# A change to a kernel

A Trainium2 kernel in raw Bass. Each change is traced through the code before it is run; then its result is given, and at the end why.

## The inputs

From the reference program:

~~~python
D_MODEL = 2048
BATCH = 1
SEQ = 256
DEPTH = 2
N_A_LAYERS = DEPTH // 2
N_B_LAYERS = DEPTH - N_A_LAYERS
RWKV_HEAD = 64
RWKV_HEADS = D_MODEL // RWKV_HEAD
D_DECAY_LORA = max(32, int(round(1.8 * D_MODEL ** 0.5 / 32)) * 32)
D_AAA_LORA = max(32, int(round(1.8 * D_MODEL ** 0.5 / 32)) * 32)
D_GATE_LORA = max(32, int(round(0.6 * D_MODEL ** 0.8 / 32)) * 32)
GN_EPS = 64e-5
MOBA_HEAD_DIM = 128
MOBA_HEADS = D_MODEL // MOBA_HEAD_DIM
MOBA_BLOCK = 256
MOBA_TOPK = 3
MOBA_Q_CHUNK = 32
NEG = -1e30
D_FF = ((8 * D_MODEL // 3 + 255) // 256) * 256
ALPHA = (2 * DEPTH) ** 0.25
BETA = (8 * DEPTH) ** -0.25
LN_EPS = 1e-5
kernel_name = "yoco_rwkv7_moba_deepnorm"
_drawn_inputs = setup_inputs
def setup_inputs(seed: int = 0) -> dict:
    key = jax.random.key(seed)
    ks = iter(jax.random.split(key, 40))
    f32 = jnp.float32
    D, F, H, N = D_MODEL, D_FF, RWKV_HEADS, RWKV_HEAD
    A, Bn = N_A_LAYERS, N_B_LAYERS
    HD = MOBA_HEADS * MOBA_HEAD_DIM
    def dense(shape, fan_in, scale=1.0):
        return jax.random.normal(next(ks), shape, f32) * (scale * fan_in ** -0.5)
    def noise(shape, s):
        return jax.random.normal(next(ks), shape, f32) * s
    ratio = jnp.arange(D, dtype=f32) / (D - 1)
    w0_base = -6.0 + 5.0 * ratio ** 0.85 + 0.5
    return {
        "x": jax.random.normal(next(ks), (BATCH, SEQ, D), f32),
        "a_mix": jax.random.uniform(next(ks), (A, 6, D), f32, 0.1, 0.9),
        "a_w_r": dense((A, D, D), D),
        "a_w_k": dense((A, D, D), D),
        "a_w_v": dense((A, D, D), D),
        "a_w_o": dense((A, D, D), D, BETA),
        "a_w0": w0_base[None, :] + noise((A, D), 0.1),
        "a_w1": dense((A, D, D_DECAY_LORA), D, 0.1),
        "a_w2": dense((A, D_DECAY_LORA, D), D_DECAY_LORA, 0.1),
        "a_a0": noise((A, D), 0.1),
        "a_a1": dense((A, D, D_AAA_LORA), D, 0.1),
        "a_a2": dense((A, D_AAA_LORA, D), D_AAA_LORA, 0.1),
        "a_g1": dense((A, D, D_GATE_LORA), D),
        "a_g2": dense((A, D_GATE_LORA, D), D_GATE_LORA),
        "a_k_k": 0.85 + noise((A, D), 0.02),
        "a_k_a": 1.0 + noise((A, D), 0.02),
        "a_r_k": -0.04 + noise((A, H, N), 0.02),
        "a_lnx_w": 1.0 + noise((A, D), 0.02),
        "a_lnx_b": noise((A, D), 0.02),
        "kv_w_k": dense((D, HD), D),
        "kv_w_v": dense((D, HD), D),
        "b_w_q": dense((Bn, D, HD), D),
        "b_w_o": dense((Bn, HD, D), HD, BETA),
        "ffn_w_gate": dense((DEPTH, D, F), D),
        "ffn_w_up": dense((DEPTH, D, F), D),
        "ffn_w_down": dense((DEPTH, F, D), F, BETA),
        "ln1_w": 1.0 + noise((DEPTH, D), 0.02),
        "ln1_b": noise((DEPTH, D), 0.02),
        "ln2_w": 1.0 + noise((DEPTH, D), 0.02),
        "ln2_b": noise((DEPTH, D), 0.02),
    }
def setup_inputs(seed=0):
    import zlib
    import numpy as np
    out = dict(_drawn_inputs(seed))
    spreads = {}
    factors = {'a_w1': 8.0,
     'a_w2': 8.0,
     'a_a0': 5.771,
     'a_a1': 8.0,
     'a_a2': 8.0,
     'a_k_k': 8.0,
     'a_k_a': 8.0,
     'a_r_k': 7.811,
     'a_lnx_w': 8.0,
     'a_lnx_b': 8.0}
    for name, (base, spread) in spreads.items():
        noise = np.random.default_rng([zlib.crc32(name.encode()), seed]).standard_normal(out[name].shape)
        drawn = base * np.exp(spread * noise) if base else spread * noise
        out[name] = __import__('jax').numpy.asarray(drawn.astype(out[name].dtype))
    for name, factor in factors.items():
        out[name] = (out[name] * factor).astype(out[name].dtype)
    return out
~~~

## The kernel

This version passes the check below. Parts that the changes do not touch are left out, as marked.

~~~python
from contextlib import ExitStack
import numpy as np
import concourse.bass as bass
from concourse import mybir
F32 = mybir.dt.float32
F32R = mybir.dt.float32r
ALU = mybir.AluOpType
ACT = mybir.ActivationFunctionType
AX = mybir.AxisListType
P = 128
D = 2048
T = 256
TT = T // P
KT = D // P
NB = 512
NJ = D // NB
FF = 5632
FT = FF // P
# ... lines 19 to 25 stand in the diff
CJ = KT // KC
CF = FT // KC
LR = 96
LG = 256
HD = 64
CHUNK = 64
PAIRS = D // P
GROUPS = PAIRS // 2
EARLY = GROUPS // 2
LATE = GROUPS - EARLY
TURNS = [("value", 4), ("value", 5), ("gate", 0), ("gate", 1), ("value", 6), ("value", 7)] + [("gate", g) for g in range(2, GROUPS)]
UNITS = {"value": KT * TT, "gate": 2 * TT}
SOME = {"sums": 2, "state1": 1, "inner3": 1, "outer3": 1, "outer4": 2, "inner5": 3, "outer5": 4}
FILL = (
    {"inner1": 3, "outer1": 2, "inner2": 2, "state1": 3, "inner3": 2, "outer3": 3, "outer4": 2, "inner5": 3, "outer5": 4},
    SOME,
    {"sums": 2, "state1": 1, "inner3": 1, "outer3": 1, "outer4": 1, "inner5": 4, "outer5": 4},
    SOME,
    SOME,
    {"sums": 2, "state1": 1, "inner3": 1, "outer3": 3, "outer4": 2, "inner5": 3, "outer5": 4},
    {"sums": 4, "state1": 4, "inner3": 2, "outer3": 3, "outer4": 4, "inner5": 3, "outer5": 4},
    {"inner1": 4, "sums": 2, "state1": 2, "inner3": 4, "outer3": 2, "inner4": 2, "outer4": 2, "inner5": 2},
)
WHOLE = 4
ZOUT = [(0, ch) for ch in range(WHOLE, 7)] + [(1, ch) for ch in range(7)] + [(0, 7), (1, 7)]
ZMADE = {4: 1, 5: 2, 6: 3, 0: 4, 1: 5, 2: 6, 3: 7, 7: 8}
STEPS = 8
KEPT = 4
OUT = [(0, ch) for ch in range(5)] + [(1, 0), (0, 5)] + [(1, ch) for ch in range(1, 6)] + [(0, 6), (0, 7), (1, 6), (1, 7)]
LEVELS = 6
RING2 = KT // 2
LORA_BANKS = (4, 2, 6)
XPIECES = (0, 2, 4, 6, 8, 12, 16)
NX = len(XPIECES) - 1
PIECES = (0, 2, 4, 8, 12, 16)
NP = len(PIECES) - 1
HEADS = 16
DEPTH = 2
ALPHA = float((2 * DEPTH) ** 0.25)
LN_EPS = 1e-5
GN_EPS = 64e-5
NEG = -1e30
SCALE = float(P) ** -0.5
DECAY = float(np.exp(-0.5))
C_ID, C_TI, C_IND, C_I64, C_LM, C_AR, C_CAP = np.cumsum(
    [0, P, P, 2, CHUNK, LEVELS * CHUNK, 2 * CHUNK]).tolist()
C_END = C_CAP + 3 * P
def constants():
    i = np.arange(P)
    s, t = i[:, None], i[None, :]
    same = s // CHUNK == t // CHUNK
    c = np.zeros((P, C_END), np.float32)
    c[:, C_ID:C_ID + P] = s == t
    c[:, C_TI:C_TI + P] = np.where(same & (s <= t), -DECAY, 0)
    c[:, C_IND:C_IND + 2] = np.where(s // CHUNK == np.arange(2)[None, :], -DECAY, 0)
    s, t = i[:, None] % CHUNK, np.arange(CHUNK)[None, :]
    c[:, C_I64:C_I64 + CHUNK] = s == t
    for l in range(LEVELS):
        m = 2 ** l
        a, b = (s, t) if l else (t, s)
        c[:, C_LM + l * CHUNK:C_LM + (l + 1) * CHUNK] = (s == t) | ((a // (2 * m) == b // (2 * m)) & (a // m % 2 == 1) & (b // m % 2 == 0))
    c[:, C_AR:C_AR + CHUNK] = s < t
    c[:, C_AR + CHUNK:C_AR + 2 * CHUNK] = s <= t
    s, t = i[:, None], i[None, :]
    cap = np.where(t <= s, 3e38, NEG / SCALE)
    c[:, C_CAP:C_CAP + P] = cap
    c[:, C_CAP + P:C_CAP + 2 * P] = 3e38
    c[:, C_CAP + 2 * P:C_CAP + 3 * P] = cap
    return c
PH = {}
_c = _j = 0
for _name, _jobs, _per in (("proj", 10, CJ), ("wo", NJ, CJ), ("up0", 2 * FB, CJ), ("down0", NJ, CF), ("kvq", 12, CJ),
                           ("ao", NJ, CJ), ("up1", 2 * FB, CJ), ("down1", NJ, CF)):
    assert _c % RING == 0 and _j % 2 == 0
    PH[_name] = (_c, _j)
    _c += _jobs * _per - (WHOLE if _name == "wo" else 0)
    _j += _jobs
CHUNKS = _c
LANDED = {PH[n][0] + RING + e: e for n in ("up0", "kvq", "up1") for e in range(PLAIN)}
class Count:
    def __init__(self, sem):
        self.sem, self.base, self.n = sem, 0, 0
    def up(self, ins):
        ins.then_inc(self.sem, 1)
# ... lines 110 to 119 left out
def trunk(nc, x, rows, rwkv_rows, lora, w, consts, ln_rows, y):
    with ExitStack() as ctx:
# ... lines 122 to 136 left out
        raw = sb("raw", [P, RING, KC, NB])
        with ExitStack() as early:
            rec2 = sb("rec2", [P, 8192], stack=early)
        whi = sb("whi", [P, RING, KC, NB], F32R)
# ... lines 141 to 203 left out
        XT = [tmp(place, 2, 4 * CHUNK) for place in ("rec2", "a2t")]
# ... lines 205 to 218 left out
        rawf = raw[:].rearrange("p s k n -> p s (k n)").rearrange("p s (k n) -> p s k n", k=FK)
        H = carve(common, 0, TT, D)
# ... lines 221 to 225 left out
        land = carve(big, 88 * KB, PLAIN, KC, NB)
# ... lines 227 to 239 left out
        raw_landed = [sem(f"raw_landed{s}") for s in range(RING)]
        hi_done, split_done, chunk_used = sem("hi_done"), sem("split_done"), sem("chunk_used")
# ... lines 242 to 276 left out
        xhat_done, ln_tr, ln_aff, ln_hi, h_done = (sem(n) for n in ("xhat_done", "ln_tr", "ln_aff", "ln_hi", "h_done"))
# ... lines 278 to 283 left out
        def _(sp):
            def chunk(c, s, src):
                if not isinstance(c, int) or c >= RING:
                    sp.wait_ge(split_done, c - (RING - 1))
                sp.dma_start(raw[:, s], src.rearrange("(k p) n -> p k n", p=P)).then_inc(raw_landed[s], 16)
# ... lines 289 to 293 left out
            def stream_first(c0, m, done):
                for ch in range(CJ):
                    rows = m[ch * KC * P:(ch + 1) * KC * P, 0:NB]
                    if c0 + ch in LANDED:
                        s = ch % RING
                        sp.wait_ge(raw_landed[s], (c0 // RING + 1) * 16)
                        sp.wait_ge(chunk_used, done)
                        sp.dma_start(land[:, ch - RING], rows.rearrange("(k p) n -> p k n", p=P)).then_inc(raw_landed[s], 16)
                    else:
                        chunk(c0 + ch, ch % RING, rows)
            def stream_next(c0, m, cs):
                for ch in range(CJ):
                    rows = m[ch * KC * P:(ch + 1) * KC * P, cs]
                    if ch < PLAIN:
                        sp.wait_ge(chunk_used, c0 - CJ + ch + 1)
                        sp.wait_ge(raw_landed[ch], ((c0 + ch) // RING) * 16)
                        sp.dma_start(raw[:, ch], rows.rearrange("(k p) n -> p k n", p=P)).then_inc(raw_landed[ch], 16)
# ... lines 311 to 340 left out
            for n in range(LATE * KT // FK):
                if n == RING:
                    sp.wait_ge(chunk_used, PH["wo"][0])
# ... lines 344 to 347 left out
                if n < RING:
                    sp.wait_ge(split_done, PH["wo"][0] - RING + n + 1)
# ... lines 350 to 354 left out
            for g in range(WHOLE):
                sp.wait_ge(fill_used, LATE * KT // FK - RING + g + 1)
                sp.dma_start(raw[:, g], w["o"][g * KC * P:(g + 1) * KC * P, 0:NB].rearrange("(k p) n -> p k n", p=P)).then_inc(fill_landed[g], 16)
# ... lines 358 to 386 left out
        def _(pool):
# ... lines 388 to 423 left out
            def then(k, ins):
                pstep.up(ins)
# ... lines 426 to 456 left out
            pool.wait_ge(chunk_used, PH["wo"][0])
# ... lines 458 to 480 left out
            pool.wait_ge(chunk_used, PH["wo"][0] + RING)
# ... lines 482 to 495 left out
            load_wb(1, chunk_used, PH["kvq"][0])
# ... lines 497 to 501 left out
            pool.wait_ge(chunk_used, PH["down1"][0])
# ... lines 503 to 508 left out
        def _(pe):
            mm, tr = nc.tensor.matmul, nc.tensor.transpose
            def chunk(c, ch, parity, kt, hi, lo):
                s = (ch + (CF * parity if kt == FT else 0)) % RING
                pe.wait_ge(split_done, c + (ch + 1))
                for k2 in range(KC):
                    k = ch * KC + k2
                    for t in range(TT):
                        o, tok = ps[:, 2 * parity + t, :], slice(t * P, (t + 1) * P)
                        mm(o, hi[:, k, tok], whi[:, s, k2, :], start=(k == 0), stop=False)
                        mm(o, hi[:, k, tok], wlo[:, s, k2, :], start=False, stop=False)
                        last = mm(o, lo[:, k, tok], whi[:, s, k2, :], start=False, stop=(k == kt - 1))
                last.then_inc(chunk_used, 1)
# ... lines 522 to 525 left out
            def last_job(c, u, kt, hi, lo):
                per = kt // KC
                kept = 2 * RING if c + per == CHUNKS else RING
# ... lines 529 to 531 left out
                for t in range(TT):
                    tok = slice(t * P, (t + 1) * P)
                    for ch in range(per - kept, per):
                        s = (ch + (CF if kt == FT else 0)) % RING
                        wh, wl = (held_hi[ch - per + kept], held_lo[ch - per + kept]) if ch < per - RING else (whi[:, s], wlo[:, s])
                        if t == 0:
                            pe.wait_ge(split_done, c + ch + 1)
# ... lines 539 to 543 left out
                        if t == 1:
                            last.then_inc(chunk_used, 1)
# ... lines 546 to 805 left out
            def out_parts(n):
                for _ in range(n):
# ... lines 808 to 811 left out
                    last = mm(ps[:, t, :], zf[:, KC * g + k2, t * P:(t + 1) * P], raw[:, g, k2, :], start=(g == 0 and k2 == 0), stop=False)
# ... lines 813 to 862 left out
                else:
                    z_turned(1, 6)
                inner(s, 5)
                between("inner5")
                if more:
                    products(s + 1, 1)
                else:
                    z_turned(2, 5)
                outer(s, 5)
                between("outer5")
                if more:
                    values(s + 1)
            for n in range(3):
                c, j = n * NJ * CJ, n * NJ
                first_job(c, j // 2, act_ready, n * (KT // KC))
                if n == 2:
                    pe.wait_ge(masks_in, 16)
                    decays(0)
                if n == 0:
                    pe.wait_ge(lora2_copied, 2 * NJ)
                job(c + CJ, j // 2, 1, KT, ahi, alo)
                if n < 2:
                    jobs(c + 2 * CJ, j + 2, NJ - 2, KT, ahi, alo)
            for b in range(2):
                pe.wait_ge(bank_free[b], 6)
            transposes_of(0)
            fill(6)
            for a in range(2):
                products(0, a)
            fill(7)
            values(0)
            fill(7)
            decays(1)
            for s in range(GROUPS):
                slot(s)
            pe.wait_ge(zt_kept, 1)
            z_turned(3, 4)
            pe.wait_ge(zt_kept, 3)
            solutions(GROUPS - 1)
            out_parts(2)
            z_turned(4, 2)
            pe.wait_ge(zt_kept, 4)
            for a in (1, 0):
                chunks_of(GROUPS - 1, a)
            out_parts(2)
            state(GROUPS - 1, 1, lambda: out_parts(1))
            pe.wait_ge(gate_kept, GROUPS)
            z_turned(5, 3)
            out_parts(1)
            state(GROUPS - 1, 2)
            out_parts(2)
            state(GROUPS - 1, 3)
            out_parts(4)
            for q in lq:
                pe.wait_ge(q["y_set"], GROUPS)
            z_turned(6, 6)
            out_parts(4)
            c, j = PH["wo"]
            def z_chunk(e):
                b, ch = ZOUT[e]
                if ch == 0:
                    pe.wait_ge(bank_free[b], j // 2 + 1)
                pe.wait_ge(z_tr_done, ZMADE[ch])
                pe.wait_ge(split_done, c + e + 1)
                for k2 in range(KC):
                    k = ch * KC + k2
                    for t in range(TT):
                        o, tok, s = ps[:, 2 * b + t, :], slice(t * P, (t + 1) * P), e % RING
                        mm(o, ahi[:, k, tok], whi[:, s, k2, :], start=(b == 1 and k == 0), stop=False)
                        mm(o, ahi[:, k, tok], wlo[:, s, k2, :], start=False, stop=False)
                        last = mm(o, alo[:, k, tok], whi[:, s, k2, :], start=False, stop=(k == KT - 1))
                last.then_inc(chunk_used, 1)
            for e in range(len(ZOUT)):
                z_chunk(e)
                if e == 8:
                    z_turned(GROUPS - 1, 5)
            last_two(c + len(ZOUT), j + 2, KT, ahi, alo)
            def normed_job(n, name):
                c, j = PH[name]
# ... lines 942 to 955 stand in the diff
                        last = mm(ps[:, t, :], hF[:, k, tok], raw[:, ch, k2, :], start=(k == 0), stop=False)
                    if t:
                        last.then_inc(chunk_used, 1)
                for b in range(NJ):
                    turned(0, b)
                pe.wait_ge(bank_free[0], j // 2 + 1)
                for ch in range(PLAIN):
                    plain(0, ch)
                for b in range(NJ):
                    turned(1, b)
                for ch in range(PLAIN):
                    plain(1, ch)
                for ch in range(PLAIN, CJ):
                    pe.wait_ge(ln_hi, n * CJ + ch - PLAIN + 1)
                    chunk(c, ch, 0, KT, ahi, alo)
                pe.wait_ge(ln_hi, (n + 1) * CJ)
                job(c + CJ, j // 2, 1, KT, ahi, alo)
            def ffn(layer):
                c0, j0 = PH[f"up{layer}"]
                u0 = layer * FB
                def h_transposes(i):
                    pe.wait_ge(bank_free[1], i + (j0 // 2 + 2 - u0))
                    for f in range(4):
                        for t in range(TT):
                            last = tr(ps[:, 4 + f // 2, (f % 2) * T + t * P:(f % 2) * T + (t + 1) * P], gtmp[:, t, f * P:(f + 1) * P], ident[:])
                    last.then_inc(h_tr, 1)
                normed_job(2 * layer, f"up{layer}")
                with pe.Fori(0, FB - 1) as i:
                    job(i * (2 * CJ) + (c0 + 2 * CJ), i + (j0 // 2 + 1), 0, KT, ahi, alo)
                    h_transposes(i + u0)
                    job(i * (2 * CJ) + (c0 + 3 * CJ), i + (j0 // 2 + 1), 1, KT, ahi, alo)
                    pe.wait_ge(hlo_done, i + (u0 + 1))
                c, j = PH[f"down{layer}"]
                pe.wait_ge(hlo_done, u0 + FB - 1)
                pe.wait_ge(bank_free[0], j // 2 + 1)
                for ch in range(CF):
                    if ch == CF - KC:
                        pe.wait_ge(hlo_done, u0 + FB)
                    chunk(c, ch, 0, FT, hThi, hTlo)
                    if ch == 1:
                        h_transposes(u0 + FB - 1)
                job(c + CF, j // 2, 1, FT, hThi, hTlo)
                last_two(c + 2 * CF, j + 2, FT, hThi, hTlo)
            ffn(0)
            normed_job(1, "kvq")
            jobs(PH["kvq"][0] + 2 * CJ, PH["kvq"][1] + 2, 6, KT, ahi, alo)
            c, j = PH["kvq"][0] + 2 * NJ * CJ, PH["kvq"][1] + 2 * NJ
            job(c, j // 2, 0, KT, ahi, alo)
            def heads_tr(i):
                pe.wait_ge(bank_free[i // 2 % 2], (j + i // 2) // 2 + 2)
                if i >= 2:
                    pe.wait_ge(pt_set, i - 1)
                for h in range(2):
                    hs = slice((2 * i + h) * P, (2 * i + h + 1) * P)
                    for n in range(4):
                        last = tr(ps[:, 4 + h, n * P:(n + 1) * P], (Qn, Kn)[n // 2][:, n % 2, hs], ident[:])
                last.then_inc(qk_tr, 1)
            def scores(i):
                pe.wait_ge(qkt_set, i + 1)
                if i >= 2:
                    pe.wait_ge(o_kept if i - 2 < KEPT else olo_set, i - 1)
                qkt = QKT[i % 2]
                for h in range(2):
                    mm(ps[:, 6 + h, 0:P], qkt[:, h, 0:P], qkt[:, h, 2 * P:3 * P], start=True, stop=True)
                    last = mm(ps[:, 6 + h, P:3 * P], qkt[:, h, P:2 * P], qkt[:, h, 2 * P:4 * P], start=True, stop=True)
                last.then_inc(s_made, 1)
            def probs_tr(i):
                pe.wait_ge(p_normed, i + 1)
                if i + 1 < STEPS:
                    pe.wait_ge(qkt_set, i + 2)
                for h in range(2):
                    for n in range(3):
                        last = tr(ps[:, 4 + h, n * P:(n + 1) * P], Sm[i % 2][:, h, n * P:(n + 1) * P], ident[:])
                last.then_inc(pt_made, 1)
            def heads_out(i):
                pe.wait_ge(pt_set, i + 1)
                if i + 1 < STEPS:
                    pe.wait_ge(s_read, i + 2)
                else:
# ... lines 1035 to 1041 left out
            def out_chunk(e):
# ... lines 1043 to 1046 left out
                pe.wait_ge(split_done, PH["ao"][0] + e + 1)
                for k2 in range(KC):
                    k = ch * KC + k2
                    for t in range(TT):
                        o, tok, s = ps[:, 2 * b + t, :], slice(t * P, (t + 1) * P), e % RING
                        mm(o, ahi[:, k, tok], whi[:, s, k2, :], start=(k == 0), stop=False)
                        mm(o, ahi[:, k, tok], wlo[:, s, k2, :], start=False, stop=False)
                        last = mm(o, alo[:, k, tok], whi[:, s, k2, :], start=False, stop=(k == KT - 1))
                last.then_inc(chunk_used, 1)
# ... lines 1056 to 1091 left out
        def _(act):
            A = nc.scalar.activation
            def split_hi(c, u, n):
                for ch in range(n):
                    s = (c + ch if isinstance(c, int) else ch) % RING
                    act.wait_ge(raw_landed[s], ((c + ch) // RING + 1 if isinstance(c, int) else u + ch // RING + 1) * 16)
                    src = raw[:, s]
                    if isinstance(c, int) and c + ch in LANDED:
                        src = land[:, LANDED[c + ch]]
                        act.wait_ge(chunk_used, c + ch - LANDED[c + ch] - RING)
                    elif not isinstance(c, int) or c + ch >= RING:
                        act.wait_ge(chunk_used, c + (ch - RING + 1))
                    nc.scalar.copy(whi[:, s], src).then_inc(hi_done, 1)
# ... lines 1105 to 1135 left out
            def project(c0, n, dst, col=0):
                with act.Fori(0, n // 2) as i:
                    for b in range(2):
                        split_hi(i * (2 * CJ) + (c0 + b * CJ + RING), i * (2 * CJ // RING) + (c0 + b * CJ + RING) // RING, CJ)
                        act.wait_ge(chunk_used, i * (2 * CJ) + (c0 + (b + 1) * CJ))
# ... lines 1141 to 1152 left out
            def evacuate(c0, b, dst):
                act.wait_ge(chunk_used, c0 + (b + 1) * CJ)
# ... lines 1155 to 1255 left out
                    outer(s, 1, lambda: (keep_gate(3), solutions(s - 1, 0)))
                else:
                    outer(s, 1, (lambda: solutions(s - 1, 0)) if s else None)
                if s and more:
                    own_decays(s + 1)
                outer(s, 2)
                if s == 7:
                    keep_gate(4)
                    keep_gate(5)
                if s in (0, 5):
                    keep({0: 4, 5: 6}[s])
                outer(s, 3)
                if s:
                    outputs(s - 1)
                if s == 7:
                    keep_gate(6)
                if more:
                    turned(s + 1, 0)
                outer(s, 4)
                if s == 7:
                    for g, bank in ((0, 4), (1, 6), (2, 5)):
                        keep_zt(g, bank)
                if s == 2:
                    keep(5)
                if more:
                    turned(s + 1, 1)
                if s == 6:
                    keep(7)
                if s == 2:
                    keep_gate(0)
                outer(s, 5)
                if more:
                    first(s + 1)
                if s in (2, 6):
                    keep_gate({2: 1, 6: 2}[s])
                if more:
                    for a in (1, 0):
                        value_part(s + 1, a)
                if s:
                    squares(s - 1)
                if s + 2 < GROUPS:
                    decays(s + 2)
            keep_zt(3, 4)
            for a in (1, 0):
                solutions(GROUPS - 1, a)
            keep_gate(GROUPS - 1)
            outputs(GROUPS - 1)
            c = PH["wo"][0]
            def z_hi(g, src):
                k = slice(g * KC, (g + 1) * KC)
                if g >= WHOLE:
                    act.wait_ge(z_tr, g + 1)
                nc.scalar.copy(ahi[:, k], src).then_inc(zhi_done, 1)
            def z_bank(bank):
                return ps[:, bank, :].rearrange("p (k t) -> p k t", k=KC)
            z_hi(4, z_bank(2))
            z_hi(5, z_bank(3))
            split_hi(c, 0, 1)
            split_hi(c + 1, 0, 1)
            squares(GROUPS - 1)
            z_hi(6, z_bank(6))
            split_hi(c + 2, 0, 1)
            for g in range(WHOLE):
                z_hi(g, zf[:, KC * g:KC * (g + 1)])
            split_hi(c + 3, 0, 10)
            z_hi(7, z_bank(5))
            split_hi(c + 13, 0, len(ZOUT) + (NJ - 2) * CJ - 13)
            def quiet_jobs(c0, n, kt):
                per = kt // KC
                with act.Fori(0, n // 2 - 1) as i:
                    split_hi(i * (2 * per) + (c0 + RING), i * (2 * per // RING) + (c0 + RING) // RING, 2 * per)
                c = c0 + (n - 2) * per + RING
                split_hi(c, c // RING, 2 * per - RING)
            def norm_affine(n, c0):
                def affine(t):
                    for b in range(NJ):
                        act.wait_ge(ln_tr, (n * TT + t) * NJ + b + 1)
                        for k2 in range(4):
                            k = 4 * b + k2
# ... lines 1335 to 1343 stand in the diff
                nc.scalar.copy(whi[:, PLAIN], raw[:, PLAIN]).then_inc(hi_done, 1)
                affine(1)
            def held_out():
                act.wait_ge(bank_free[0], (PH["down1"][1] + NJ - 2) // 2 + 2)
                for ch in range(CHUNKS - 2 * RING, CHUNKS):
                    s, late = ch % RING, ch >= CHUNKS - RING
                    act.wait_ge(raw_landed[s], (ch // RING + 1) * 16)
                    if late:
                        act.wait_ge(chunk_used, ch - 2 * RING + 1)
                    nc.scalar.copy(whi[:, s] if late else held_hi[ch - CHUNKS + 2 * RING], raw[:, s]).then_inc(hi_done, 1)
            def ffn(layer):
                c0, _ = PH[f"up{layer}"]
                u0 = layer * FB
                def hidden_hi(i, f0):
                    act.wait_ge(h_tr, i + 1)
                    A(hThi[:, f0, :], ps[:, 4:6, :].rearrange("p a (k t) -> p (a k) t", k=2), ACT.Copy).then_inc(hhi_done, 1)
                split_hi(c0 + RING, c0 // RING + 1, CJ)
                act.wait_ge(chunk_used, c0 + CJ)
                A(gtmp, ps[:, 0:2, :], ACT.Silu).then_inc(bank_free[0], 1)
                split_hi(c0 + RING + CJ, c0 // RING + 1 + CJ // RING, CJ)
                act.wait_ge(h_done, (1 if layer == 0 else 3) * TT)
                with act.Fori(0, FB - 1) as i:
                    c = i * (2 * CJ) + (c0 + 2 * CJ)
                    u = i * (2 * CJ // RING) + (c0 + 2 * CJ) // RING
                    split_hi(c + RING, u + 1, CJ)
                    act.wait_ge(h_tr, i + (u0 + 1))
                    act.wait_ge(chunk_used, c + CJ)
                    A(gtmp, ps[:, 0:2, :], ACT.Silu).then_inc(bank_free[0], 1)
                    hidden_hi(i + u0, bass.ds(i * 4, 4))
                    split_hi(c + (RING + CJ), u + (1 + CJ // RING), CJ)
                c = PH[f"down{layer}"][0] + RING
                split_hi(c, c // RING, 1)
                hidden_hi(u0 + FB - 1, slice((FB - 1) * 4, FB * 4))
                split_hi(c + 1, c // RING, NJ * CF - RING - 1 - layer * 2 * RING)
            norm_affine(0, PH["up0"][0])
            ffn(0)
            norm_affine(1, PH["kvq"][0])
            c = PH["kvq"][0]
            split_hi(c + RING, c // RING + 1, CJ + 6)
            act.wait_ge(h_done, 2 * TT)
            for b in range(2):
                if b == 1:
                    split_hi(c + RING + CJ + 6, 0, 2)
                act.wait_ge(chunk_used, c + (b + 1) * CJ)
                nc.scalar.copy(Kn[:, :, b * NB:(b + 1) * NB], ps[:, 2 * b:2 * b + 2, :]).then_inc(bank_free[b], 1)
            project(c + 2 * CJ, 2, Kn, 2 * NB)
            project(c + NJ * CJ, NJ, Vn)
            q0 = c + 2 * NJ * CJ
            def keep_q(b):
                act.wait_ge(chunk_used, q0 + (b + 1) * CJ)
                nc.scalar.copy(Qn[:, :, b * NB:(b + 1) * NB], ps[:, 2 * (b % 2):2 * (b % 2) + 2, :]).then_inc(bank_free[b % 2], 1)
            def probs(i):
                sm, mx = Sm[i % 2], asm[i % 2]
                act.wait_ge(nm_set, i + 1)
                for h in range(2):
                    A(sm[:, h, 0:P], sm[:, h, 0:P], ACT.Exp, bias=mx[:, 0, 0, h:h + 1], scale=SCALE, accum_out=mx[:, 1, 0, h:h + 1])
                    last = A(sm[:, h, P:3 * P], sm[:, h, P:3 * P], ACT.Exp, bias=mx[:, 0, 1, h:h + 1], scale=SCALE, accum_out=mx[:, 1, 1, h:h + 1])
                last.then_inc(p_set, 1)
            def keep_pt(i):
                act.wait_ge(pt_made, i + 1)
                nc.scalar.copy(PT[i % 2], ps[:, 4:6, 0:3 * P]).then_inc(pt_set, 1)
            def keep_out(i):
                act.wait_ge(o_made, i + 1)
                if i < KEPT:
                    nc.scalar.copy(okept[:, i], ps[:, 6:8, 0:T]).then_inc(o_kept, 1)
                    return
                act.wait_ge(chunk_used, min(PH["ao"][0], PH["ao"][0] - CJ + i + 1))
                nc.scalar.copy(ahi[:, 2 * i:2 * i + 2], ps[:, 6:8, 0:T]).then_inc(ohi_set, 1)
            def hand_over(i):
                act.wait_ge(chunk_used, PH["ao"][0] - CJ + i + 1)
                nc.scalar.copy(ahi[:, 2 * i:2 * i + 2], okept[:, i]).then_inc(ohi_set, 1)
            A(nsmall[:, 0:1], rstd[:, 0:1], ACT.Exp)
            split_hi(q0 + RING, 0, CJ)
            keep_q(0)
            for p in range(STEPS):
                ahead = q0 + CJ + 4 * p + RING
                split_hi(ahead, 0, 1)
                if p == 5:
                    hand_over(0)
# ... lines 1423 to 1448 left out
        def _(dve):
            V = nc.vector
            step = Count(dve_step)
            def then(ins):
                step.up(ins)
# ... lines 1454 to 1466 left out
            def split_lo(c, n, s0=0):
                for ch in range(n):
                    s = (s0 + ch) % RING
                    dve.wait_ge(hi_done, c + (ch + 1))
                    src = land[:, LANDED[c + ch]] if isinstance(c, int) and c + ch in LANDED else raw[:, s]
                    V.tensor_tensor(wlo[:, s], src, whi[:, s].bitcast(F32), ALU.subtract).then_inc(split_done, 1)
# ... lines 1473 to 1491 left out
            split_lo(0, RING - 1)
            def mix(n, m, g):
                if n:
                    dve.wait_ge(chunk_used, n * NJ * CJ - CJ + g + 1)
                if n < 2 and (g >= 2 or n):
                    dve.wait_ge(act_ready, n * (KT // KC) + g - 1)
                for k2 in range(KC):
                    k = g * KC + k2
                    ins = mixed(xxT[:, k] if n == 2 else mtmp[:, g % 2, k2], m, k)
                ins.then_inc(mix_done, 1)
# ... lines 1502 to 1545 left out
            def quiet(c0, n, kt=KT):
                per = kt // KC
                with dve.Fori(0, n // 2) as i:
                    split_lo(i * (2 * per) + (c0 + RING), 2 * per)
            def splits(c0, b, asides, n=4):
                for part in range(n):
                    split_lo(c0 + b * CJ + RING + 2 * part, 2, 2 * part % RING)
# ... lines 1553 to 1556 left out
            def splits_and_mix(n, m):
                for g in range(CJ):
                    split_lo(n * NJ * CJ - CJ + RING + g, 1, g % RING)
# ... lines 1560 to 1568 left out
            split_lo(RING - 1, 1, RING - 1)
# ... lines 1570 to 1594 left out
            def first_block(g, a):
                q = lq[a]
                dve.wait_ge(q["g_set"], g + 1)
                ins = V.tensor_tensor(XT[g % 2][:, a].rearrange("p (h t c) -> p h t c", h=2, t=TT),
                                      G[g % 2][:, a, 0, :, 0].rearrange("p t h c -> p h t c"),
                                      mask_lv[:, 0].unsqueeze(1).unsqueeze(1).broadcast_to([P, 2, TT, CHUNK]), ALU.mult)
                if a:
                    ins.then_inc(first_set, 1)
# ... lines 1603 to 1652 left out
            dve.wait_ge(chunk_used, PH["wo"][0])
# ... lines 1654 to 1702 left out
                group_norm(GROUPS - 2, part)
            state(GROUPS - 1, 2)
            c = PH["wo"][0]
            def z_lo(g, src):
                k = slice(g * KC, (g + 1) * KC)
                dve.wait_ge(zhi_done, ZMADE[g])
                V.tensor_tensor(alo[:, k], src, ahi[:, k].bitcast(F32), ALU.subtract).then_inc(z_tr_done, 1)
            def z_bank(bank):
                return ps[:, bank, :].rearrange("p (k t) -> p k t", k=KC)
            def finish(g):
                yv, vv, gv = (m[:, :, g * 2 * P:(g + 1) * 2 * P] for m in (R_, KN_, L_))
                dve.wait_ge(parw_in[g % 2], 16 * (g // 2 + 1))
                dve.wait_ge(gate_kept, g + 1)
                then(V.tensor_tensor(yv, yv, bcast_row(parw[:, g % 2]), ALU.mult))
                then(V.tensor_tensor(yv, yv, vv, ALU.add))
                V.tensor_tensor(yv, yv, gv, ALU.mult).then_inc(last_z, 1)
            dve.wait_ge(bonus_set, GROUPS)
            z_lo(4, z_bank(2))
            z_lo(5, z_bank(3))
            split_lo(c, 1)
            group_norm(GROUPS - 1, 0)
            group_norm(GROUPS - 1, 1)
            split_lo(c + 1, 1, 1)
            z_lo(6, z_bank(6))
            split_lo(c + 2, 1, 2)
            for g in range(WHOLE):
                z_lo(g, zf[:, KC * g:KC * (g + 1)])
            for n in range(2, 6):
                split_lo(c + n + 1, 1, (n + 1) % RING)
                group_norm(GROUPS - 1, n)
            dve.wait_ge(y_normed, GROUPS)
            split_lo(c + 7, 1, 7 % RING)
            finish(GROUPS - 1)
            split_lo(c + 8, 5)
            z_lo(7, z_bank(5))
            def residual(c0, kt, n):
                per = kt // KC
                done = [c0 + (b + 1) * per for b in range(NJ)]
                if n in (0, 2):
                    order = (ZOUT, OUT)[n // 2]
                    done = [c0 + 1 + max(e for e, (b, _) in enumerate(order) if b == 0)] + [c0 + len(order) + m * per for m in range(3)]
                at = c0 + RING + {0: 9, 1: 1, 2: 2 * CJ - RING, 3: 1}[n]
                ends = [n + RING for n in done[:3]] + done[3:]
                if n in (0, 2):
                    ends[0] -= 1
                for b in range(NJ):
                    for ch in range(at, ends[b]):
                        s = ch % RING
                        e = ch - CHUNKS + 2 * RING
                        wh, wl = (held_hi[e], held_lo[e]) if 0 <= e < RING else (whi[:, s], wlo[:, s])
                        dve.wait_ge(hi_done, ch + 1)
                        V.tensor_tensor(wl, raw[:, s], wh.bitcast(F32), ALU.subtract).then_inc(split_done, 1)
                    at = ends[b]
                    if b == NJ - 1:
                        break
                    dve.wait_ge(chunk_used, done[b])
                    if b == 0 and n == 0:
                        dve.wait_ge(h0_in, 16)
                    cs = slice(b * NB, (b + 1) * NB)
                    V.scalar_tensor_tensor(out=Zn[:, :, cs], in0=H[:, :, cs], scalar=ALPHA, in1=ps[:, 2 * (b % 2):2 * (b % 2) + 2, :],
                                           op0=ALU.mult, op1=ALU.add).then_inc(bank_free[b % 2], 1)
                    dve.wait_ge(bank_free[b % 2], (c_jobs[n] + b) // 2 + 2)
                    for t in range(TT):
                        V.bn_stats(stats[:, t, b, :], Zn[:, t, cs])
            def last_block(c0, kt, n, t):
                c_next = c0 + NJ * kt // KC - (WHOLE if n == 0 else 0)
                cs = slice((NJ - 1) * NB, NJ * NB)
                if t == 0:
                    dve.wait_ge(tile_done, n + 1)
                else:
                    dve.wait_ge(chunk_used, c_next)
                ins = V.scalar_tensor_tensor(out=Zn[:, t, cs], in0=H[:, t, cs], scalar=ALPHA, in1=ps[:, 2 + t, :], op0=ALU.mult, op1=ALU.add)
                if t == 0 and c_next == CHUNKS:
                    then(ins)
                elif t == 0:
                    ins.then_inc(split_done, 1)
                    dve.wait_ge(split_done, c_next + 1)
                else:
# ... lines 1781 to 1789 stand in the diff
                V.tensor_scalar(var[:, t:t + 1], mv[:, t, 1:2], LN_EPS, None, ALU.add).then_inc(var_set, 1)
            def centred(n, t, b):
                if b == 0:
                    dve.wait_ge(root_set, n * TT + t + 1)
# ... lines 1794 to 1800 stand in the diff
            def norm(n, c_prev, kt, c0):
                for t in range(TT):
# ... lines 1803 to 1809 stand in the diff
                for g in range(PLAIN):
                    split_act(n, g)
            c_jobs = [PH["wo"][1], PH["down0"][1], PH["ao"][1], PH["down1"][1]]
            def natural(n, t, j):
                if j == 0:
                    dve.wait_ge(wb_in, (n + 1) * 16)
                    then(V.tensor_tensor(H[:, t], Zn[:, t], wb[:, 0], ALU.mult))
                else:
                    V.tensor_tensor(H[:, t], H[:, t], wb[:, 1], ALU.add).then_inc(h_done, 1)
            def natural_and_split(n, c0):
                c = c0 + CJ
                for t in range(TT):
                    for j in range(2):
                        split_lo(c, 2, c % RING)
                        natural(n, t, j)
                        c += 2
                split_lo(c, c0 + RING + 2 * CJ - c, c % RING)
            def ffn(layer):
                c0, j0 = PH[f"up{layer}"]
                u0 = layer * FB
                def multiply(c_end, up_seen):
                    dve.wait_ge(bank_free[0], up_seen)
                    dve.wait_ge(chunk_used, c_end)
                    V.tensor_tensor(gtmp, gtmp, ps[:, 2:4, :], ALU.mult).then_inc(bank_free[1], 1)
                def hidden_lo(i, f0):
                    dve.wait_ge(hhi_done, i + 1)
                    V.tensor_tensor(hTlo[:, f0, :], ps[:, 4:6, :].rearrange("p a (k t) -> p (a k) t", k=2),
                                    hThi[:, f0, :].bitcast(F32), ALU.subtract).then_inc(hlo_done, 1)
                natural_and_split(2 * layer, c0)
                with dve.Fori(0, FB - 1) as i:
                    c = i * (2 * CJ) + (c0 + 2 * CJ)
                    multiply(c, i + (j0 // 2 + 2))
                    split_lo(c + RING, CJ)
                    hidden_lo(i + u0, bass.ds(i * 4, 4))
                    split_lo(c + (RING + CJ), CJ)
                multiply(c0 + FB * 2 * CJ, j0 // 2 + FB + 1)
                split_lo(PH[f"down{layer}"][0] + RING, 1)
                hidden_lo(u0 + FB - 1, slice((FB - 1) * 4, FB * 4))
            residual(PH["wo"][0], KT, 0)
            norm(0, PH["wo"][0], KT, PH["up0"][0])
            ffn(0)
            residual(PH["down0"][0], FT, 1)
            norm(1, PH["down0"][0], FT, PH["kvq"][0])
            natural_and_split(1, PH["kvq"][0])
            quiet(PH["kvq"][0] + 2 * CJ, 6)
            q0 = PH["kvq"][0] + 2 * NJ * CJ
            def ahead(at):
                split_lo(q0 + at + RING, 1, at % RING)
            def keep_qkt(i):
                dve.wait_ge(qk_tr, i + 1)
                if i >= 2:
                    dve.wait_ge(s_made, i - 1)
                V.tensor_copy(QKT[i % 2], ps[:, 4:6, :]).then_inc(qkt_set, 1)
            def maxima(i):
                sm, mx = Sm[i % 2], asm[i % 2][:, 0]
                dve.wait_ge(s_made, i + 1)
                if i >= 2:
                    dve.wait_ge(pt_made, i - 1)
                V.tensor_tensor(sm, ps[:, 6:8, 0:3 * P], cap.unsqueeze(1).broadcast_to([P, 2, 3 * P]), ALU.min).then_inc(s_read, 1)
                dve.wait_ge(s_read, i + 1)
                V.tensor_reduce(mx[:, 0], sm[:, :, 0:P], AX.X, ALU.max)
                then(V.tensor_reduce(mx[:, 1], sm[:, :, P:3 * P], AX.X, ALU.max))
                V.tensor_scalar(mx, mx, NEG / SCALE, -SCALE, ALU.max, ALU.mult).then_inc(nm_set, 1)
            def norm_probs(i):
                sm, rs = Sm[i % 2], asm[i % 2][:, 2]
                dve.wait_ge(p_set, i + 1)
                then(V.reciprocal(rs, asm[i % 2][:, 1]))
                V.tensor_tensor(sm[:, :, 0:P], sm[:, :, 0:P], rs[:, 0].unsqueeze(2).broadcast_to([P, 2, P]), ALU.mult)
                V.tensor_tensor(sm[:, :, P:3 * P], sm[:, :, P:3 * P], rs[:, 1].unsqueeze(2).broadcast_to([P, 2, 2 * P]),
                                ALU.mult).then_inc(p_normed, 1)
            def out_lo(i):
                dve.wait_ge(ohi_set, i + 1)
                V.tensor_tensor(alo[:, 2 * i:2 * i + 2], okept[:, i] if i < KEPT else ps[:, 6:8, 0:T],
                                ahi[:, 2 * i:2 * i + 2].bitcast(F32), ALU.subtract).then_inc(olo_set, 1)
            split_lo(q0 + RING, CJ)
            dve.wait_ge(cap_in, 16)
            for p in range(STEPS):
                at = CJ + 4 * p
                keep_qkt(p)
# ... lines 1889 to 1949 left out
~~~

## The check

Each version is built for the chip and then run in the instruction-level simulator with its race detector on. The run must end, and the outputs must be finite and agree with the reference within bounds. A version can fail by a data race, a semaphore race, a deadlock, NaN or inf, wrong values, a read of memory that it has not written, or a refusal by the build. The simulator fills memory that was never written with NaN and refuses most reads of bytes that still belong to an earlier tile.

## Change 1, to the kernel above

~~~diff
--- before.py
+++ after.py
@@ -19,7 +19,7 @@
 FB = FF // NB
 KC = 2
 RING = 4
-PLAIN = 3
+PLAIN = 2
 SOLID = 2
 FK = 4
 FU = FK * 2
@@ -942,14 +942,14 @@
                 def turned(t, b):
                     pe.wait_ge(xhat_done, (n * TT + t) * NJ + b + 1)
                     if t:
-                        pe.wait_ge(ln_aff, n * TT * NJ + b + 1)
+                        pe.wait_ge(ln_aff, n * TT * CJ + 2 * (b + 1))
                     for k2 in range(4):
                         k = 4 * b + k2
                         last = tr(ps[:, 4 + b, k2 * P:(k2 + 1) * P], Zn[:, t, k * P:(k + 1) * P], ident[:])
                     last.then_inc(ln_tr, 1)
                 def plain(t, ch):
                     tok = slice(t * P, (t + 1) * P)
-                    pe.wait_ge(ln_aff, (n * TT + t) * NJ + ch // 2 + 1)
+                    pe.wait_ge(ln_aff, (n * TT + t) * CJ + ch + 1)
                     pe.wait_ge(raw_landed[ch], (c // RING + 1) * 16)
                     for k2 in range(KC):
                         k = ch * KC + k2
@@ -1335,9 +1335,10 @@
                             ins = A(hF[:, k, t * P:(t + 1) * P], ps[:, 4 + b, k2 * P:(k2 + 1) * P], ACT.Identity,
                                     scale=lnT[:, (n * 2) * KT + k:(n * 2) * KT + k + 1],
                                     bias=lnT[:, (n * 2 + 1) * KT + k:(n * 2 + 1) * KT + k + 1])
-                            if t == 0 and k < PLAIN:
+                            if t == 0 and k % KC == 0 and k < PLAIN * KC:
                                 ins.then_inc(hi_done, 1)
-                        ins.then_inc(ln_aff, 1)
+                            if k % KC == KC - 1:
+                                ins.then_inc(ln_aff, 1)
                 affine(0)
                 act.wait_ge(raw_landed[PLAIN], (c0 // RING + 1) * 16)
                 act.wait_ge(chunk_used, c0 + PLAIN - RING + 1)
@@ -1781,9 +1782,9 @@
                     ins.then_inc(bank_free[1], 1)
                     dve.wait_ge(bank_free[1], (c_jobs[n] + NJ - 1) // 2 + 2)
                 ins = V.bn_stats(stats[:, t, NJ - 1, :], Zn[:, t, cs])
-                if c_next < CHUNKS:
+                if c_next < CHUNKS and t:
                     ins.then_inc(split_done, 1)
-                    dve.wait_ge(split_done, c_next + 2 + t)
+                    dve.wait_ge(split_done, c_next + PLAIN)
                 else:
                     then(ins)
                 then(V.bn_aggr(mv[:, t, :], stats[:, t]))
@@ -1794,7 +1795,7 @@
                 cs = slice(b * NB, (b + 1) * NB)
                 V.tensor_scalar(Zn[:, t, cs], Zn[:, t, cs], mv[:, t, 0:1], rstd[:, t:t + 1], ALU.subtract, ALU.mult).then_inc(xhat_done, 1)
             def split_act(n, g):
-                dve.wait_ge(ln_aff, (n * TT + 1) * NJ + g // 2 + 1)
+                dve.wait_ge(ln_aff, (n * TT + 1) * CJ + g + 1)
                 k = slice(g * KC, (g + 1) * KC)
                 then(V.tensor_copy(ahi[:, k], hF[:, k]))
                 V.tensor_tensor(alo[:, k], hF[:, k], ahi[:, k].bitcast(F32), ALU.subtract).then_inc(ln_hi, 1)
@@ -1803,7 +1804,14 @@
                     last_block(c_prev, kt, n, t)
                     for b in range(NJ):
                         centred(n, t, b)
-                for g in range(PLAIN, CJ):
+                split_lo(c0 + PLAIN, 1, PLAIN)
+                dve.wait_ge(raw_landed[RING - 1], (c0 // RING + 1) * 16)
+                dve.wait_ge(chunk_used, c0)
+                V.tensor_copy(whi[:, RING - 1], raw[:, RING - 1]).then_inc(hi_done, 1)
+                split_act(n, PLAIN)
+                split_lo(c0 + RING - 1, 1, RING - 1)
+                split_act(n, RING - 1)
+                for g in range(RING, CJ):
                     split_act(n, g)
                     split_lo(c0 + g, 1, g % RING)
                 dve.wait_ge(chunk_used, c0 + PLAIN)
~~~

### Trace

**1. The diff, hunk by hunk.**
- `PLAIN = 2`: moves every use of PLAIN: `LANDED`, `land`, `stream_next`, `normed_job`, `norm_affine`, `norm`.
- `turned`, `plain`: `ln_aff` thresholds go from 4 to 8 per token tile. PSUM banks 4 to 7 and 0, 1 are unchanged.
- `affine`: `hi_done` on k = 0, 2; `ln_aff` on each odd k2.
- `last_block`: bn_stats of t = 0 no longer raises `split_done`; the wait becomes `c_next + PLAIN`.
- `split_act`: the new `ln_aff` threshold.
- `norm`: DVE now copies `raw[:, 3]` to `whi[:, 3]` and raises `hi_done`; chunks 2 and 3 are reordered.

**2. Do the ln_aff counts agree?** KT = 16, KC = 2, CJ = 8, NJ = 4. `affine(t)` runs b = 0..3 with four k2 each, and increments at k2 = 1, 3. That is 8 per t and 16 per n.
- First trip: `plain(0, 0)` at n = 0 waits for 1, raised by k = 1.
- Middle: `plain(1, 1)` waits for 8 + 2 = 10, raised by k = 3 of t = 1. `turned(1, 2)` waits for 6, so bank 6 has been read through k = 11.
- Last: `split_act(1, 7)` waits for 24 + 8 = 32, the final value.

All come from ACT in order, so these close on `if k % KC == KC - 1`.

**3. Do split_done and hi_done still count one per chunk?** For split_done, t = 0 gives c_next + 1 from `ins.then_inc(split_done, 1)`; t = 1 gives c_next + 2 from bn_stats, and the wait is for c_next + 2. The t = 0 bn_stats goes through `then(ins)` instead. The two plain chunks are accounted for. Then `split_lo` takes c0+2, c0+3, and c0+4..c0+7.

For hi_done, `affine(0)` gives c0+1 and c0+2 at k = 0, 2. These are different instructions from the ln_aff ones at k = 1, 3, so no instruction carries both. ACT's copy of `whi[:, PLAIN]` (slot 2) gives c0+3. The DVE copy of slot 3 gives one more, and the next ACT copy, chunk c0+4, gives another. The totals agree; who raises c0+4 first is taken up in step 6.

**4. Do the raw and land streams still fit?** LANDED holds c0+4 and c0+5. Chunk c0+6 now goes through `chunk`, which waits `split_done >= c0+3`: chunk c0+2 has been copied by ACT and subtracted by DVE, so raw slot 2 is free. Chunk c0+7 waits for c0+4, which is after the DVE copy and the subtraction of slot 3. In `stream_next`, slots 0 and 1 wait for chunk_used past c0 and c0+1. Its else branch for ch = 2 is left out. `land` shrinks from 12 KB to 8 KB per partition at the same start, so there is no space question.

**5. Overwrites and deadlock.** ACT's slot 2 copy waits `chunk_used >= c0 - 1`, so chunk c0-2 is used. The DVE copy waits `chunk_used >= c0`, so c0-1 is used; `raw_landed[3]` is waited at its c0 count. PE takes chunk c0+2 after ln_hi 1 and split_done c0+3. DVE gives ln_hi in the order 2, 3, 4..7, 0, 1, matching `n * CJ + ch - PLAIN + 1`. ACT's split of c0+6 needs chunk_used c0+3, for which PE needs only chunk 2. DVE's wait for c0+2 uses needs only plain chunks. No cycle appears. The new operands are SBUF to SBUF on VectorE, with the same start partition, so they are legal.

**6. Which increment meets `hi_done >= c0 + 4`?** The new lines:
`V.tensor_copy(whi[:, RING - 1], raw[:, RING - 1]).then_inc(hi_done, 1)`
then later `split_lo(c0 + RING - 1, 1, RING - 1)`, which begins `dve.wait_ge(hi_done, c + (ch + 1))`, that is c0+4, and reads `whi[:, 3]`.

ACT, after `affine(1)`, runs `split_hi(c0 + RING, c0 // RING + 1, CJ)`. Its first trip is chunk c0+4, slot 0. That chunk is in LANDED with e = 0, so its waits are `raw_landed[0] >= (c0//4 + 2) * 16` and `chunk_used >= c0 + 4 - 0 - 4 = c0`. It then issues a copy with `.then_inc(hi_done, 1)`.

Does either wait follow the DVE copy? The count chunk_used = c0 was already required by `last_block` at t = 1, before the norm ended. The landing waits only for `raw_landed[s]` and `chunk_used, done`, and sp's preceding `chunk(c0+3)` waits for split_done c0. None depends on the DVE copy.

Does `affine(1)` depend on it? Its last input is `ln_tr`, from `turned(1, 3)`, which needs `xhat_done` of the last `centred(n, 1, 3)`. In DVE order that precedes `split_lo(c0 + 2)` and the copy. After that point ACT has four short activations and DVE has one subtraction plus the copy, with nothing between the engines. ACT can therefore raise hi_done from c0+3 to c0+4, and even to c0+5 with chunk c0+5 (also `chunk_used >= c0`), before the DVE copy increments.

**7. Does anything else separate them?** The wait meant for the DVE copy can be met by ACT's write of `whi[:, 0]`. Between the copy and the wait stands `split_act(n, PLAIN)`, with a `then` whose waiting lines are left out. If it waits on a later DVE instruction, FIFO order may in practice make slot 3 complete. The Trainium skill's Vector engine page says the per-op drain does not make a same-engine read after write safe, that a semaphore or one intervening DVE op does remove the stale read. So the data hazard is likely masked, yet the count itself still mixes increments from two engines that nothing orders. Before the change, chunk c0+3 was copied by ACT and every printed hi_done increment came from ACT in sequence.

The same holds for the wait of c0+5 at `split_lo(c0 + 4)`: on hi_done alone, ACT's c0+4 and c0+5 could meet it, or ACT's c0+4 with the DVE one.

**8. Remaining places.** `natural_and_split` starts at c0+8, after chunks c0+2..c0+7, so its range has no gap. The kvq call of ACT covers c0+4 onward with the same integer path, so the race recurs at n = 1. `split_act(n, 2)` writes `ahi[:, 4:6]` after chunk_used c0, so earlier readers have ended.

**9. Weighing.** Counts, slots and progress all close, so a hang or wrong values are unlikely. The one open fault is hi_done: DVE's new increment and ACT's increment for chunk c0+4 are unordered, and the wait for c0+4 can be met by either. A detector that judges by order should refuse this in the first norm, on any timing. The doubt is whether the in-order DVE queue is taken to put its own increment before its wait and so satisfy the detector. The forecast is a semaphore race.

Verdict before the run: it fails with a semaphore race (chance of passing: 22 in 100).

### Result

The version passed the check.

## Why change 1 passed

A near version deadlocked:

~~~text
DeadlockException: Deadlock detected!
simulate(): machine quiescent with 65 timeline(s) still parked — deadlock:
  core 0 I-13475: parked on SemWait { wait: SyncWait { sync_type: semaphore, id: 225, ant_name: Some("ln_tr"), wait_mode: sem_ge_imm, wait_value: Some(9), wait_reg: None }, receive_overhead_ns: 8 }
  core 0 I-16276: parked on SemWait { wait: SyncWait { sync_type: semaphore, id: 104, ant_name: Some("hi_done"), wait_mode: sem_ge_imm, wait_value: Some(372), wait_reg: None }, receive_overhead_ns: 7 }
[cut]
~~~

From that version to this one:

~~~diff
--- before.py
+++ after.py
@@ -1805,5 +1805,12 @@
                     for b in range(NJ):
                         centred(n, t, b)
-                for g in range(PLAIN, CJ):
+                split_lo(c0 + PLAIN, 1, PLAIN)
+                dve.wait_ge(raw_landed[RING - 1], (c0 // RING + 1) * 16)
+                dve.wait_ge(chunk_used, c0)
+                V.tensor_copy(whi[:, RING - 1], raw[:, RING - 1]).then_inc(hi_done, 1)
+                split_act(n, PLAIN)
+                split_lo(c0 + RING - 1, 1, RING - 1)
+                split_act(n, RING - 1)
+                for g in range(RING, CJ):
                     split_act(n, g)
                     split_lo(c0 + g, 1, g % RING)
~~~

The easiest break was chunk c0+3. With `PLAIN = 2`, `affine(0)` raises `hi_done` for two chunks, ACT's `whi[:, PLAIN]` copy raises a third, and `split_hi(c0 + RING, ...)` resumes at c0+4. Only `V.tensor_copy(whi[:, RING - 1], raw[:, RING - 1]).then_inc(hi_done, 1)` fills slot 3 and its count.

The near version lacks it. In the first norm, later ACT copies met DVE's waits, one chunk late. The phase sizes 80, 28, 176 and 88 end `down0` at 372, so DVE's last subtraction in `residual` waits for 372 while ACT stops at 371. ACT waits for `ln_tr` 9, the first of `norm_affine(1, ...)`, whose transposes need DVE's later `xhat_done`. The message shows both waits. In that norm, chunk c0+3's low part had been taken against an old `whi`; no printed run shows that error.

The second incrementer is harmless. The code's rule: DVE queues its own increment before `split_lo(c0 + RING - 1, 1, RING - 1)`, the `then` in `split_act(n, PLAIN)` between them waits on a later DVE instruction, which shows that increment complete, and DVE has already seen c0+3. The wait for c0+4 thus needs no ACT increment, and c0+5 needs ACT's c0+4 copy.

On a chip. No chip run of this version is shown, and a pass in the simulator leaves that open.

The trace in hindsight. Step 6's finding holds: ACT's copy of c0+4 is indeed unordered with the DVE copy. Step 7 goes wrong where "can be met by ACT's write of `whi[:, 0]`" takes this to make the wait ambiguous. The wait sits behind DVE's own increment and behind the wait in `split_act`'s `then`, which shows that increment complete, so an early ACT increment only overshoots a threshold already reached. The printed order in `norm` shows it: copy, `split_act(n, PLAIN)`, then `split_lo`.

Step 7 repeats the error for c0+5: DVE's own increment is already shown complete by then, so the wait needs just ACT's c0+4, and ACT raises c0+4 and c0+5 in order. It also noticed that the intervening DVE work separates copy from read, then let the mere mixing of engines outweigh it. Step 8's recurrence of the race at n = 1 and step 9's semaphore race fall with these.

Step 3 counted the DVE copy correctly as chunk c0+3, but did not ask what its absence would cause. Step 2 was wrong to call 32 the final value of `ln_aff`: `normed_job(2 * layer, f"up{layer}")` gives n = 2 for layer 1, where `split_act(2, 7)` waits for 48; the formulas agree there too. The trace named no other fault.

To carry over. When a change moves where chunk splitting starts, give every chunk one increment of the running count, and every chunk that is split one write. When a second engine supplies one, ask whether the waiting engine's own earlier increment, once a wait or an explicit drain has shown it complete, already satisfies the threshold before calling the wait ambiguous.
